# A change to a kernel

A Trainium2 kernel in raw Bass. Each change is traced through the code before it is run; then its result is given, and at the end why.

## The inputs

From the reference program:

~~~python
D_MODEL = 1024
BATCH = 1
SEQ = 256
DEPTH = 1
HEAD_DIM = 64
GRID_W = 64
NA_HEADS = 8
NA_WIN_ROWS = 8
NA_WIN_COLS = 16
NA_QCOL_BLOCK = 16
NA_KCOL_BLOCK = NA_QCOL_BLOCK + NA_WIN_COLS
DIL_CONFIGS = ((128, 1), (512, 4), (2048, 16))
DIL_HEADS_PER_GROUP = 4
DIL_N_GROUPS = len(DIL_CONFIGS)
DIL_QBLOCK = 64
ROT_DIM = HEAD_DIM // 4
ROPE_THETA = 500000.0
NA_WIDTH = NA_HEADS * HEAD_DIM
DIL_WIDTH = DIL_N_GROUPS * DIL_HEADS_PER_GROUP * HEAD_DIM
DIL_OUT_WIDTH = DIL_HEADS_PER_GROUP * HEAD_DIM
IN_WIDTH = 3 * NA_WIDTH + 3 * DIL_WIDTH + 2 * D_MODEL
PEER_HEADS = 8
PEER_NKEYS = 128
PEER_NEXPERTS = PEER_NKEYS * PEER_NKEYS
PEER_QDIM = 256
PEER_TOPK = 16
PEER_CHUNK = 256
PLE_DIM = 256
RMS_EPS = 1e-6
N_META = 16
EPS = 1e-6
SB_HEADS = 8
SB_HEAD_DIM = D_MODEL // 16
SB_WIDTH = SB_HEADS * SB_HEAD_DIM
SB_BLOCK = 128
GLA_HEADS = 4
GLA_DV = D_MODEL // 8
GLA_DK = GLA_DV // 2
GLA_WIDTH = GLA_HEADS * GLA_DV
GLA_KW = GLA_HEADS * GLA_DK
GLA_GATE_RANK = 16
def setup_inputs(seed=0):
    out = dict(first_inputs(seed))
    for name, value in second_inputs(seed + 1).items():
        if name != "x":
            out[name + "_2"] = value
    return out
def setup_inputs(seed=0):
    import zlib
    import numpy as np
    out = dict(_drawn_inputs(seed))
    spreads = {}
    factors = {'qk_norm_dil': 2.736,
     'norm_ple': 3.172,
     'b_gate_up_2': 2.716,
     'sb_norm_g_2': 9.507,
     'gla_norm_g_2': 16.177,
     'norm2_g_2': 9.083,
     'norm_f_g_2': 8.279}
    for name, (base, spread) in spreads.items():
        noise = np.random.default_rng([zlib.crc32(name.encode()), seed]).standard_normal(out[name].shape)
        drawn = base * np.exp(spread * noise) if base else spread * noise
        out[name] = jnp.asarray(drawn.astype(out[name].dtype))
    for name, factor in factors.items():
        out[name] = (out[name] * factor).astype(out[name].dtype)
    return out
~~~

## The kernel

This version passes the check below. Parts that the changes do not touch are left out, as marked.

~~~python
from contextlib import ExitStack
import numpy as np
import concourse.bass as bass
from concourse import mybir
F32 = mybir.dt.float32
F32R = mybir.dt.float32r
U32 = mybir.dt.uint32
ALU = mybir.AluOpType
ACT = mybir.ActivationFunctionType
AX = mybir.AxisListType
P = 128
D = 1024
DC = D // P
TILES = 2
SEQ = TILES * P
EPS = 1e-6
NEG = -1e30
META = 16
HEAD = 64
# ... lines 20 to 27 stand in the diff
PAIRS = QK_HEADS // 2
V_COLS = (NA_HEADS + DIL_HEADS) * HEAD
SB_HEADS = 8
GLA_HEADS, GLA_DK, GLA_DV = 4, 64, 128
RANK = 16
GLA_TAU = 16.0
LEVELS = 8
# ... lines 35 to 41 stand in the diff
PE_SLOTS = tuple(s for s in range(RING) if s not in DVE_SLOTS)
PHASES = 4
PAIR_HEADS = 2
PICKS = PEER_HEADS // PAIR_HEADS
PICK_ITERS = ITERS // PICKS
WSLOTS = 4
UNIT = 2048
HALF = UNIT // 2
# ... lines 50 to 62 left out
SIG_AT = PAIRS * SEQ + TILES * V_COLS
_at = 0
CONST = {}
for _name, _n in (("ident", P), ("decay", (LEVELS + 2) * P), ("pairs", LEVELS * P), ("later", P), ("ones", P),
                  ("causal", P), ("causal_neg", P), ("iota", TOPK), ("rope", TILES * 2 * ROT_HALF),
                  ("na_cols", GRID_W), ("decay_meta", META)):
# ... lines 69 to 71 left out
def constants():
# ... lines 73 to 82 left out
        half = 1 << (level - 1)
# ... lines 84 to 110 left out
    dil = np.where(seen, 0.0, NEG).astype(np.float32).reshape(TILES, P, DIL_GROUPS * SEQ)
    return c, np.ascontiguousarray(dil.transpose(1, 0, 2))
def build(nc, a, out):
    ctx = ExitStack()
    with ctx:
        def sb(name, shape, dt=F32):
            return ctx.enter_context(nc.sbuf_tensor(name, [P, *shape], dt))
        sems = {}
        def sem(name):
            if name not in sems:
                sems[name] = ctx.enter_context(nc.semaphore(name))
            return sems[name]
        with ExitStack() as early:
# ... lines 124 to 126 left out
            hT_high = sb_early("hT_high", [DC, SEQ])
            hT_low = sb_early("hT_low", [DC, SEQ])
# ... lines 129 to 131 left out
        ring = sb("ring", [RING, 2 * D])
        query2T = sb("query2T", [PEER_HEADS, P])
        sbk = sb("sbk", [4, META + SEQ])
        sbv = sb("sbv", [3, 512])
        gv = sb("gv", [512])
        state = sb("state", [2, GLA_DV])
        diag = sb("diag", [RING, P])
        pick_tmp = sb("pick_tmp", [13 * PAIR_HEADS * TOPK + 1024 + PAIR_HEADS])
        wring = sb("wring", [WSLOTS, UNIT])
        work = sb("work", [7168])
        X = sb("X", [TILES, D])
        hn = sb("hn", [TILES, D])
        hT = sb("hT", [DC, META + SEQ])
        const = sb("const", [N_CONST])
        gain = sb("gain", [1, D])
        head_gain = sb("head_gain", [2, 512])
        gain_col = sb("gain_col", [3, DC])
        keys1 = sb("keys1", [2, KEYS])
        keys2 = sb("keys2", [PEER_HEADS, KEYS])
        pT = sb("pT", [2, SEQ])
        w_lr = sb("w_lr", [DC, RANK])
        w_gu = sb("w_gu", [GLA_HEADS * GLA_DK])
        eidx = sb("eidx", [TILES, SLOTS], U32)
        gates = sb("gates", [TILES, SLOTS])
        slot_idx = sb("slot_idx", [RING], U32)
        dot = sb("dot", [RING])
        act_dot = sb("act_dot", [RING])
        weight = sb("weight", [len(DVE_SLOTS)])
# ... lines 160 to 166 stand in the diff
            lo, hi = CONST[name]
            return const[0:rows, lo:hi]
        ident = cst("ident")
        decay = cst("decay")
        pairs = cst("pairs").rearrange("p (l t) -> p l t", l=LEVELS)
        zeros = decay[:, 0:P]
        flat = ring[:, :, :].rearrange("p a b -> p (a b)")
        def cut(base, at, *shape):
            n = int(np.prod(shape))
            v = base[:, at:at + n]
# ... lines 177 to 181 left out
        qkT = cut(flat, 0, PAIRS, SEQ)
        val = cut(flat, PAIRS * SEQ, TILES, V_COLS)
        sig = cut(flat, SIG_AT, TILES, 2 * D)
        na_bias = cut(flat, 11776, NA_HEADS, 6 * GRID_W)
        dil_mask = cut(flat, 14848, TILES, DIL_GROUPS * SEQ)
# ... lines 187 to 195 left out
        qpT = cut(work, 0, 2 * PEER_HEADS, SEQ)
        tk = {n: cut(pick_tmp, PAIR_HEADS * TOPK * k, PAIR_HEADS, TOPK)
              for k, n in enumerate(("v1", "v2", "i1f", "i2f", "sc", "pos", "pa", "pb", "ia", "ib", "i1", "i2", "exp"))}
        at = len(tk) * PAIR_HEADS * TOPK
        cand = cut(pick_tmp, at, PAIR_HEADS, TOPK * TOPK)
        cand_gone = cut(pick_tmp, at + 512, PAIR_HEADS, TOPK * TOPK)
        top_sum = cut(pick_tmp, at + 1024, PAIR_HEADS)
        keys_gone = cut(pick_tmp, at, 2 * PAIR_HEADS, KEYS)
        onehot = cut(pick_tmp, at, 2, PAIR_HEADS * TOPK * TOPK)
# ... lines 205 to 210 left out
        gkT = cut(work, 4864, 2, META + P)
        lg = cut(work, 5152, 256)
        lrT = cut(work, 5408, META + P)
# ... lines 214 to 240 left out
        def filled(eng, name):
            b, turn = job[name]
            eng.wait_ge(sem(f"bank_filled{b}"), turn + 1)
            return bank[b]
# ... lines 245 to 285 left out
        def block2_steps(t):
# ... lines 287 to 289 left out
            return {0: [("norm_rows", ple), ("norm_cols", ple), *own("pick_keys", 1), ("ple_gate", t, 0)],
                    1: [("ple_gate", t, 1), ("ple_up", t), ("norm_rows", n1)],
                    2: [("norm_cols", n1), ("sbk", t)],
                    3: [*own("pick", 1), ("sbq", t), ("low_rank", t), ("stick_scores", t, 0)],
                    4: [("stick_log", t, 0), ("gla_keys", t), ("gate_up", t)],
                    5: [*own("pick_keys", 2), ("stick_sums", t, 0), *own("pick", 2), ("stick_scores", t, 1), ("sbv", t)],
                    6: [("stick_log", t, 1), ("stick_out", t, 0), ("gv", t)],
                    7: [*own("pick_keys", 3), ("stick_sums", t, 1), *own("pick", 3), ("gr", t)],
# ... lines 298 to 304 left out
                    15: [("pick", 2 + t, 0)]}
        PLAN = [{} for _ in range(PHASES)]
# ... lines 307 to 309 left out
        for g in range(1, PICKS):
            plan(0, {2 * g - 2: [("query1", g)], 2 * g - 1: [("pick_keys", 0, g)], 2 * g: [("pick", 0, g)]})
            plan(3, {3 * g - 2: [("pick_keys", 3, g)], 3 * g - 1: [("pick", 3, g)]})
        for g in range(PICKS):
            plan(0, {2 * g + 7: [("pick_keys", 1, g)], 2 * g + 8: [("pick", 1, g)]})
# ... lines 315 to 326 left out
        def _(pe):
            units = [0]
            def unit():
                n = units[0]
                units[0] += 1
                pe.wait_ge(sem(f"weights_in{n % WSLOTS}"), 16 * (n // WSLOTS + 1))
                return wring[:, n % WSLOTS, :]
            def begun(ins):
                ins.then_inc(sem("unit_begun"), 1)
            def open_bank(name):
                b = place(name)
                n, turn = job[name]
                if turn:
                    pe.wait_ge(sem(f"bank_drained{n}"), turn)
# ... lines 341 to 347 stand in the diff
                    for i in range(n):
# ... lines 349 to 359 stand in the diff
                for c in range(DC):
                    ins = nc.tensor.matmul(b[0:m, lo:lo + n_cols], hT[:, c, cols], wv[:, c, :],
                                           start=(c == 0), stop=(c == DC - 1))
                    if c == 0 and first:
                        begun(ins)
                return ins
            def to_cols(b, w, cols, first=True, at=0):
                m = cols.stop - cols.start
                wv = w.rearrange("p (c n) -> p c n", c=DC)
                for ct in range(2):
                    for c in range(DC):
                        ins = nc.tensor.matmul(b[:, at + ct * m:at + (ct + 1) * m], wv[:, c, ct * P:(ct + 1) * P],
                                               hT[:, c, cols], start=(c == 0), stop=(c == DC - 1))
                        if first and ct == 0 and c == 0:
# ... lines 374 to 380 stand in the diff
                turn_rows(f"mix{t}", X[:, t, :], P)
            def project_in(u):
                unit()
                names = [("in", u // 2, t) for t in range(TILES)]
                if u % 2 == 0:
                    for name in names:
                        open_bank(name)
                lo = 256 * (u % 2)
                for half in range(2):
# ... lines 390 to 396 left out
                    wh, wl = [v[:, k % 2, :].rearrange("p (c n) -> p c n", c=DC // 2) for v in (w_high, w_low)]
                    for t in range(TILES):
# ... lines 399 to 401 left out
                        for i in range(DC // 2):
                            c = half * DC // 2 + i
                            xh, xl = [v[:, c, t * P:(t + 1) * P] for v in (hT_high, hT_low)]
                            for j, (x, w) in enumerate(((xh, wh), (xl, wh), (xh, wl))):
                                ins = nc.tensor.matmul(sums, x, w[:, i, :], start=(c + j == 0), stop=(c + j == DC + 1))
                                if half == 0 and t == 0 and i + j == 0:
                                    begun(ins)
                        if fills_bank(k):
                            fill(ins, names[t])
                        elif t == TILES - 1:
                            ins.then_inc(sem("half_used"), 1)
            def project_gate(g, t, w):
                fill(to_rows(open_bank(("gate", g, t)), 0, w, tile_cols[t], first=(t == 0)), ("gate", g, t))
# ... lines 415 to 417 left out
            for t in range(TILES):
                pe.wait_ge(sem("qk_ready"), t + 1)
                turn_rows(("qkT", t), raw[:, t, :], P, PAIRS)
            for t in range(TILES):
                drained(pe, (("qkT", t), 4))
            def scores(n):
                t, u = divmod(n, ATT_UNITS)
                q_cols = slice(t * P, (t + 1) * P)
# ... lines 426 to 463 left out
            for n in range(TILES * ATT_UNITS):
                turn_probs(n)
                if n % 2 == 0:
                    gate_unit = unit()
# ... lines 468 to 471 left out
            for t in range(TILES):
                pe.wait_ge(sem("attn_ready"), t + 1)
                turn_rows(("attnT", t), attn[t], P, 6)
            for t in range(TILES):
                drained(pe, (("attnT", t), 1))
            for half in range(2):
                w = unit().rearrange("p (c n) -> p c n", c=4)
                for t in range(TILES):
                    b = open_bank(("na", half, t))
                    for c in range(4):
                        ins = nc.tensor.matmul(b[:, :], hT[:, c, tile_cols[t]], w[:, c, :], start=(c == 0), stop=(c == 3))
                        if c == 0 and t == 0:
                            begun(ins)
                    fill(ins, ("na", half, t))
            w = unit().rearrange("p (c n) -> p c n", c=2)
            for t in range(TILES):
                for half in range(2):
                    b = open_bank(("dil", half, t))
                    for c in range(2):
                        ins = nc.tensor.matmul(b[:, :], hT[:, 4 + c, tile_cols[t]], w[:, c, half * 512:(half + 1) * 512],
                                               start=(c == 0), stop=(c == 1))
                        if c == 0 and t == 0 and half == 0:
                            begun(ins)
                    fill(ins, ("dil", half, t))
            for t in range(TILES):
# ... lines 497 to 520 stand in the diff
            def key_scores(phase, g):
                t = PHASE_TILE[phase]
                for half in range(2):
                    b = open_bank(("key", phase, g, half))
                    for i in range(PAIR_HEADS):
                        h = PAIR_HEADS * g + i
                        e = HEAD * half
                        if phase < 2:
# ... lines 529 to 532 left out
                    fill(ins, ("key", phase, g, half))
# ... lines 534 to 541 left out
            def norm_cols(name):
                norm(name)
                drained(pe, (name, 1))
            def ple_gate_(t, half):
                name = ("ple_gate", t, half)
                b = open_bank(name)
                for u in range(2):
                    ins = to_rows(b, 256 * u, unit(), tile_cols[t], first=True)
                fill(ins, name)
            def ple_up(t):
                w = unit().rearrange("p (c n) -> p c n", c=2)
                for half in range(2):
                    b = open_bank(("ple", t, half))
                    for c in range(2):
                        ins = nc.tensor.matmul(b[:, :], pT[:, c, t * P:(t + 1) * P], w[:, c, half * 512:(half + 1) * 512],
                                               start=(c == 0), stop=(c == 1))
                        if c == 0 and half == 0:
                            begun(ins)
                    fill(ins, ("ple", t, half))
            def block2_cols(t):
                return slice(0, META + P) if t == 0 else tile_cols[t]
            def sbk_(t):
                for i in range(2):
                    fill(to_cols(open_bank(("sbk", t, i)), unit(), block2_cols(t)), ("sbk", t, i))
            def sbq_(t):
                b = open_bank(("sbq", t))
# ... lines 568 to 748 left out
            for phase in range(PHASES):
                pe.wait_ge(sem("x_ready"), PHASE_OPEN[phase])
# ... lines 751 to 768 left out
        def _(pool):
            nc.gpsimd.memset(fence[:, :], 0.0).then_inc(sem("fence_set"), 1)
            pool.wait_ge(sem("fence_set"), 1)
            for k in range(N_SPLIT):
                if k < TILES:
                    rows, high, low = rows_parts(k)
                    pool.wait_ge(sem("rows_high"), k + 1)
                    mine = slice(DC // 2, DC)
                    nc.gpsimd.tensor_tensor(low[:, mine], rows[:, mine], high[:, mine].bitcast(F32), ALU.subtract).then_inc(sem("rows_low_pool"), 1)
# ... lines 778 to 788 left out
            nc.gpsimd.tensor_tensor(bias, bias, cols, ALU.add).then_inc(sem("bias_ready"), 1)
# ... lines 790 to 796 left out
            for phase in range(PHASES):
                tile = PHASE_TILE[phase]
                table = a["experts1"] if phase < 2 else a["experts2"]
                for g in range(PICKS):
                    pool.wait_ge(sem("experts_picked"), phase * PICKS + g + 1)
                    first = g * PICK_ITERS
                    if phase == 0 and g == 0:
# ... lines 804 to 806 left out
                        first = 1
# ... lines 808 to 813 left out
        def _(sp):
            def load(n, s, at):
                sp.dma_start(wring[:, s, :], a["weights"][at]).then_inc(sem(f"weights_in{s}"), 16)
            for t in range(TILES):
                sp.dma_start(X[:, t, :], a["x"][t * P:(t + 1) * P, :]).then_inc(sem(f"x_in{t}"), 16)
# ... lines 819 to 837 left out
        def _(act):
# ... lines 839 to 847 left out
            def drain(ins, name):
                s, _ = drain_sem(name)
                ins.then_inc(s, 1)
# ... lines 851 to 859 left out
            def norm(name):
                _, x, rows, cols, n = norm_place(name)
                k = norm_no[name]
                if name in X_STATE:
                    act.wait_ge(sem("x_ready"), X_STATE[name])
                else:
                    act.wait_ge(sem("meta_in"), 16)
                v = stat[0:n, k:k + 1]
                step(nc.scalar.activation(rows, x, ACT.Square, accum_out=v))
                inv_rms(v, D, "inv_rms")
# ... lines 870 to 872 left out
            def turned(name, cols, chunks=DC):
                for half in range(-(-chunks // 4)):
                    b = filled(act, (name, half))
                    n = min(4, chunks - 4 * half)
                    drain(nc.scalar.copy(hT[:, 4 * half:4 * half + n, cols],
                                         b[:, 0:n * P].rearrange("p (c t) -> p c t", c=n)), (name, half))
            tile_cols = [slice(META + t * P, META + (t + 1) * P) for t in range(TILES)]
# ... lines 880 to 884 left out
            for blk in range(5):
                for t in range(TILES):
# ... lines 887 to 890 left out
                    drain(nc.scalar.activation(raw[:, t, blk * 512:(blk + 1) * 512], b[:, :], ACT.Copy,
# ... lines 892 to 905 left out
            for dst, src in small:
                act.dma_start(dst, src).then_inc(sem("small_in"), 16)
            assert SMALL_IN == 16 * len(small)
            for blk in range(5, 8):
                for k in range(ACT_SPLIT + 2 * (blk - 5), min(ACT_SPLIT + 2 * (blk - 4), N_SPLIT)):
                    w, high, _ = weights_half(act, k)
                    nc.scalar.copy(high, w).then_inc(sem("high_ready_act"), 1)
                n = 512 if blk < 7 else 256
                for t in range(TILES):
                    b = filled(act, ("in", blk, t))
                    drain(nc.scalar.activation(val[:, t, (blk - 5) * 512:(blk - 5) * 512 + n], b[:, 0:n], ACT.Copy,
                                               scale=mix_inv[:, t:t + 1]), ("in", blk, t))
            for t in range(TILES):
                for j in range(5):
                    b = filled(act, (("qkT", t), j))
                    drain(nc.scalar.copy(qkT[:, 4 * j:4 * j + 4, t * P:(t + 1) * P],
                                         b[:, :].rearrange("p (c t) -> p c t", c=4)), (("qkT", t), j))
            def probs(n):
# ... lines 924 to 926 left out
                if u < 4:
                    for i in range(2):
                        v = p[:, i * SEQ:(i + 1) * SEQ]
                        ins = nc.scalar.activation(v, v, ACT.Exp, bias=amax[:, 2 * (n % 2) + i:2 * (n % 2) + i + 1],
                                                   accum_out=asum[:, t, na_head(u, i):na_head(u, i) + 1])
                else:
                    ins = nc.scalar.activation(p, p, ACT.Exp, bias=amax[:, 2 * (n % 2):2 * (n % 2) + 1],
# ... lines 934 to 936 left out
            for n in range(TILES * ATT_UNITS):
                t, u = divmod(n, ATT_UNITS)
                for half in range(1 if u < 4 else 2):
# ... lines 940 to 943 left out
                    drain(nc.scalar.copy(probT[:, n % 2, 512 * half:512 * half + w], b[:, 0:w]), (("probT", t, u), half))
# ... lines 945 to 948 left out
                drain(nc.scalar.activation(sig[:, tile, 256 * g:256 * (g + 1)], b[:, 0:256], ACT.Sigmoid,
                                           scale=mix_inv[:, tile:tile + 1]), ("gate", g, tile))
            for t in range(TILES):
                turned(("attnT", t), tile_cols[t], 6)
            act.dma_start(meta_x[0:META, :], a["meta"]).then_inc(sem("meta_in"), 16)
            for t in range(TILES):
                turned(("mergedT", t), tile_cols[t])
            def next_gain(row, last):
                act.wait_ge(sem("rows_normed"), norm_no[last] + 1)
                act.dma_start(gain[:, :, :], a["gain"][row:row + 1].partition_broadcast(P)).then_inc(sem("next_gain_in"), 16)
# ... lines 959 to 967 stand in the diff
            def pick(phase, g):
                act.wait_ge(sem("top_shifted"), PICKS * phase + g + 1)
                nc.scalar.activation(tk["exp"], tk["exp"], ACT.Exp).then_inc(sem("top_exp"), 1)
# ... lines 971 to 977 stand in the diff
            def log_sigmoid(name, rows, dst, signal):
                b = filled(act, name)
                step(nc.scalar.activation(dst, b[0:rows, 0:256], ACT.Abs))
                step(nc.scalar.activation(dst, dst, ACT.Exp, scale=-1.0))
                nc.scalar.activation(dst, dst, ACT.Ln, bias=1.0).then_inc(sem(signal), 1)
            def new_cols(t):
                return (0, META + P) if t == 0 else (META + P, P)
            def sbk_(t):
                at, n = new_cols(t)
                for i in range(2):
                    b = filled(act, ("sbk", t, i))
                    drain(nc.scalar.copy(sbk[:, 2 * i:2 * i + 2, at:at + n],
                                         b[:, 0:2 * n].rearrange("p (c t) -> p c t", c=2)), ("sbk", t, i))
            def sbq_(t):
                b = filled(act, ("sbq", t))
                drain(nc.scalar.mul(sbq, b[:, :].rearrange("p (c t) -> p c t", c=4), HEAD ** -0.5), ("sbq", t))
            def low_rank(t):
                _, n = new_cols(t)
                b = filled(act, ("lr", t))
                act.wait_ge(sem("ones_set"), t + 1)
                drain(nc.scalar.copy(lrT[0:RANK, META + P - n:META + P], b[0:RANK, 0:n]), ("lr", t))
            def gla_keys(t):
                _, n = new_cols(t)
                b = filled(act, ("gk", t))
                drain(nc.scalar.copy(gkT[:, :, META + P - n:META + P], b[:, 0:2 * n].rearrange("p (c t) -> p c t", c=2)), ("gk", t))
                b = filled(act, ("gq", t))
                drain(nc.scalar.mul(gqT, b[:, 0:2 * P].rearrange("p (c t) -> p c t", c=2), GLA_DK ** -0.5), ("gq", t))
            def gate_up(t):
                log_sigmoid(("z", t), P, lg, "log_gate")
                if t == 0:
                    log_sigmoid("z_meta", META, lg_m[0:META, :], "log_gate_meta")
            def token_rows(name, t, dst, dst_meta):
                b = filled(act, (name, t))
                drain(nc.scalar.copy(dst, b[:, :]), (name, t))
                if t == 0:
                    b = filled(act, (name, "meta"))
                    drain(nc.scalar.copy(dst_meta, b[0:META, :]), (name, "meta"))
            def sbv_(t):
                token_rows("sbv", t, sbv[:, 1 + t, :], sbv[0:META, 0, :])
            def gv_(t):
                token_rows("gv", t, gv[:, :], gvm[0:META, :])
# ... lines 1019 to 1035 left out
            def stick_sums(t, hg):
                if hg:
                    act.wait_ge(sem("stick_half"), t + 1)
                for k in reversed(range(t + 2)):
                    n = META if k == 0 else P
                    b = filled(act, ("stick_w", t, hg, k))
                    drain(nc.scalar.activation(sb_a[0:n, k, :], b[0:n, :], ACT.Exp), ("stick_w", t, hg, k))
            def gla_start(t):
                if t == 0:
                    b = filled(act, "decay_meta")
                    drain(nc.scalar.activation(klm, b[:, 0:2 * META].rearrange("p (c t) -> p c t", c=2), ACT.Exp), "decay_meta")
                    b = filled(act, "klast_meta")
                    drain(nc.scalar.copy(klast[0:META, :, :], b[0:META, 0:2 * P].rearrange("p (c t) -> p c t", c=2)), "klast_meta")
            def gla_decay(t, dt):
                if dt:
                    act.wait_ge(sem("gla_qk"), 2 * t + 1)
                for i in range(3):
                    n = min(512, (LEVELS + 2) * P - 512 * i)
                    b = filled(act, ("decay", t, dt, i))
                    drain(nc.scalar.activation(expd[:, 512 * i:512 * i + n], b[:, 0:n], ACT.Exp), ("decay", t, dt, i))
            def gla_heads(t, dt):
                if t == 0:
# ... lines 1058 to 1060 left out
                    drain(nc.scalar.copy(klast[:, dt, :], b[:, 0:P]), ("klast", t, dt))
# ... lines 1062 to 1070 left out
            def query2(t, i):
                b = filled(act, ("query2", t, i))
                drain(nc.scalar.copy(query2T[:, 4 * i:4 * i + 4, :], b[:, :].rearrange("p (c t) -> p c t", c=4)), ("query2", t, i))
# ... lines 1074 to 1093 left out
        def _(dve):
# ... lines 1095 to 1103 left out
            def drain(ins, name):
                s, n = drain_sem(name)
                ins.then_inc(s, 1)
                dve.wait_ge(s, n)
            def norm(name):
                _, x, rows, cols, n = norm_place(name)
                k = norm_no[name]
                dve.wait_ge(sem("inv_rms"), k + 1)
                kind = name if name == "meta" else name[:-1]
                if kind in GAIN_ROW:
                    if kind == "ffn":
                        dve.wait_ge(sem("small_in"), SMALL_IN)
                    else:
                        dve.wait_ge(sem("next_gain_in"), 16 * GAIN_ROW[kind])
                    ins = nc.vector.scalar_tensor_tensor(out=rows, in0=x, scalar=stat[0:n, k:k + 1],
                                                         in1=gain[:, 0, :], op0=ALU.mult, op1=ALU.mult)
                    ins.then_inc(sem("rows_normed"), 1)
                    return
                nc.vector.tensor_scalar(rows, x, stat[0:n, k:k + 1], None, ALU.mult).then_inc(sem("rows_normed"), 1)
            def norm_cols(name):
                _, _, _, cols, n = norm_place(name)
# ... lines 1125 to 1128 left out
                for half in range(2):
                    b = filled(dve, (name, half))
                    drain(nc.vector.tensor_tensor(hT[:, 4 * half:4 * half + 4, cols],
# ... lines 1132 to 1141 left out
            for t in range(TILES):
                norm_cols(f"mix{t}")
                rows, high, low = rows_parts(t)
                nc.vector.tensor_copy(high, rows).then_inc(sem("rows_high"), 1)
                dve.wait_ge(sem("rows_high"), t + 1)
                mine = slice(0, DC // 2)
                nc.vector.tensor_tensor(low[:, mine], rows[:, mine], high[:, mine].bitcast(F32), ALU.subtract).then_inc(sem("rows_low_dve"), 1)
# ... lines 1149 to 1151 left out
            for blk in range(5):
                for k in range(4 * blk + 4, 4 * blk + 8):
                    split(k)
                    t = k - 4 * blk - 6
                    if t >= 0:
                        drained(dve, ("in", blk, t))
                        nc.vector.tensor_reduce(hstat[:, t, 8 * blk:8 * blk + 8], sq.rearrange("p (h d) -> p h d", d=HEAD),
                                                AX.X, ALU.add).then_inc(sem("squares_summed"), 1)
# ... lines 1160 to 1163 left out
            for t in range(TILES):
# ... lines 1165 to 1167 left out
                at = 0
# ... lines 1169 to 1180 left out
                nc.vector.tensor_tensor(x2, p[2], p[3], ALU.add).then_inc(sem("qk_ready"), 1)
# ... lines 1182 to 1193 left out
            for t in range(TILES):
                for u in range(8):
# ... lines 1196 to 1201 left out
                    m = amax[:, 2 * (n % 2):2 * (n % 2) + 2]
                    if u < 4:
# ... lines 1204 to 1206 left out
                        drain(nc.vector.scalar_tensor_tensor(out=pv, in0=b[:, :].rearrange("p (h k) -> p h k", h=2), scalar=HEAD ** -0.5,
                                                             in1=na_bias[:, na_head(u, 0):na_head(u, 1) + 1:2, j * GRID_W:(j + 4) * GRID_W],
                                                             op0=ALU.mult, op1=ALU.add), ("score", t, u, 0))
                        nc.vector.tensor_reduce(m, pv, AX.X, ALU.max, negate=True).then_inc(sem("score_max"), 1)
                    else:
                        for half in range(2):
                            w = 512 if half == 0 else 256
                            c = slice(512 * half, 512 * half + w)
                            b = filled(dve, ("score", t, u, half))
                            drain(nc.vector.scalar_tensor_tensor(out=p[:, c], in0=b[:, 0:w], scalar=HEAD ** -0.5, in1=dil_mask[:, t, c],
                                                                 op0=ALU.mult, op1=ALU.add), ("score", t, u, half))
                        nc.vector.tensor_reduce(m[:, 0:1], p, AX.X, ALU.max, negate=True).then_inc(sem("score_max"), 1)
            divide(1)
            for half in range(2):
                c = slice(512 * half, 512 * half + 512)
                for t in range(TILES):
                    b = filled(dve, ("na", half, t))
                    drain(nc.vector.tensor_tensor(hn[:, t, c], sig[:, t, c], b[:, :], ALU.mult), ("na", half, t))
            for t in range(TILES):
                for half in range(2):
                    c = slice(512 * half, 512 * half + 512)
                    b = filled(dve, ("dil", half, t))
                    g = sig[:, t, D + 512 * half:D + 512 * half + 512]
                    drain(nc.vector.tensor_tensor(g, g, b[:, :], ALU.mult), ("dil", half, t))
# ... lines 1231 to 1243 stand in the diff
                for k, (src, gone, v, i) in enumerate(sources):
                    done[k] = mark(nc.vector.max(v[:, 0:8], src))
                for k, (src, gone, v, i) in enumerate(sources):
                    after(done[k])
                    mark(nc.vector.max_index(i[:, 0:8], v[:, 0:8], src))
                for k, (src, gone, v, i) in enumerate(sources):
                    ins = nc.vector.match_replace(gone, v[:, 0:8], src, -3.0e38)
                    if last_read and last_read[k]:
                        drain(ins, last_read[k])
                    else:
                        done[k] = mark(ins)
                for k, (src, gone, v, i) in enumerate(sources):
                    after(done[k])
                    done[k] = mark(nc.vector.max(v[:, 8:16], gone))
                for k, (src, gone, v, i) in enumerate(sources):
# ... lines 1259 to 1261 left out
            def pick_keys(phase, g):
                sources = []
                for half, (v, ix) in enumerate((("v1", "i1"), ("v2", "i2"))):
                    b = filled(dve, ("key", phase, g, half))
                    for i in range(PAIR_HEADS):
                        sources.append((b[:, i * KEYS:(i + 1) * KEYS], keys_gone[:, 2 * half + i, :], tk[v][:, i, :], u32[ix][:, i, :]))
                top16(sources, [None, ("key", phase, g, 0), None, ("key", phase, g, 1)])
            def pick(phase, g):
                t = PHASE_TILE[phase]
                here = slice(PAIR_HEADS * g * TOPK, PAIR_HEADS * (g + 1) * TOPK)
                pairs_of = lambda v: v.rearrange("p (h k) -> p h k", h=PAIR_HEADS)
                flat_of = lambda v: v.rearrange("p h k -> p (h k)")
                for h in range(PAIR_HEADS):
                    n = mark(nc.vector.tensor_tensor(cand[:, h, :].rearrange("p (a b) -> p a b", a=TOPK),
                                                     tk["v1"][:, h, :].unsqueeze(2).to_broadcast([P, TOPK, TOPK]),
                                                     tk["v2"][:, h, :].unsqueeze(1).to_broadcast([P, TOPK, TOPK]), ALU.add))
                after(n)
                top16([(cand[:, h, :], cand_gone[:, h, :], tk["sc"][:, h, :], u32["pos"][:, h, :]) for h in range(PAIR_HEADS)])
                nc.vector.tensor_tensor(tk["exp"], tk["sc"], tk["sc"][:, :, 0:1].to_broadcast([P, PAIR_HEADS, TOPK]), ALU.subtract) \
                    .then_inc(sem("top_shifted"), 1)
                mark(nc.vector.tensor_single_scalar(u32["pa"], u32["pos"], 4, ALU.logical_shift_right))
                mark(nc.vector.tensor_single_scalar(u32["pb"], u32["pos"], TOPK - 1, ALU.bitwise_and))
                mark(nc.vector.tensor_copy(tk["i1f"], u32["i1"]))
                after(mark(nc.vector.tensor_copy(tk["i2f"], u32["i2"])))
                o = [onehot[:, k, :].rearrange("p (h k a) -> p h k a", h=PAIR_HEADS, k=TOPK) for k in range(2)]
                o3 = [onehot[:, k, :].rearrange("p (h a) -> p h a", a=TOPK) for k in range(2)]
                chosen = (("pa", "i1f", "ia"), ("pb", "i2f", "ib"))
                wide = [P, PAIR_HEADS * TOPK, TOPK]
                n = [mark(nc.vector.tensor_tensor(o3[k], flat_of(u32[place_]).unsqueeze(2).to_broadcast(wide),
                                                  cst("iota").unsqueeze(1).to_broadcast(wide), ALU.is_equal))
                     for k, (place_, _, _) in enumerate(chosen)]
                for k, (_, keys, _) in enumerate(chosen):
                    after(n[k])
                    n[k] = mark(nc.vector.tensor_tensor(o[k], o[k], tk[keys].unsqueeze(2).to_broadcast([P, PAIR_HEADS, TOPK, TOPK]), ALU.mult))
                for k, (_, _, dst) in enumerate(chosen):
                    after(n[k])
                    n[k] = mark(nc.vector.tensor_reduce(flat_of(tk[dst]), o3[k], AX.X, ALU.add))
                after(n[1])
                if phase >= 2:
                    dve.wait_ge(sem("peer_sum"), phase - 1)
                n = mark(nc.vector.scalar_tensor_tensor(out=pairs_of(eidx[:, t, here]), in0=tk["ia"], scalar=float(KEYS), in1=tk["ib"],
                                                        op0=ALU.mult, op1=ALU.add))
                dve.wait_ge(sem("top_exp"), PICKS * phase + g + 1)
                step(nc.vector.tensor_reduce(top_sum, tk["exp"], AX.X, ALU.add))
                step(nc.vector.reciprocal(top_sum, top_sum))
                nc.vector.tensor_tensor(pairs_of(gates[:, t, here]), tk["exp"],
                                        top_sum.unsqueeze(2).to_broadcast([P, PAIR_HEADS, TOPK]), ALU.mult).then_inc(sem("experts_picked"), 1)
# ... lines 1309 to 1314 stand in the diff
                    drained(dve, ("ple_gate", t, half))
                    b = filled(dve, ("ple", t, half))
                    drain(nc.vector.tensor_tensor(ple_gate[:, c], ple_gate[:, c], b[:, :], ALU.mult), ("ple", t, half))
                nc.vector.tensor_tensor(X[:, t, :], X[:, t, :], ple_gate, ALU.add).then_inc(sem("x_ready"), 1)
            def log_sigmoid(name, rows, dst, signal):
                b, _ = job[name]
                z = bank[b]
                drain(nc.vector.scalar_tensor_tensor(out=dst, in0=z[0:rows, 0:256], scalar=0.0, in1=dst, op0=ALU.min, op1=ALU.subtract), name)
                nc.vector.tensor_scalar(dst, dst, 1.0 / GLA_TAU, None, ALU.mult).then_inc(sem(signal), 1)
            def low_rank(t):
                dve.wait_ge(sem("x_ready"), X_STATE[f"n1{t}"])
                nc.vector.memset(lrT[0:32, :], 1.0).then_inc(sem("ones_set"), 1)
            def gate_up(t):
                dve.wait_ge(sem("log_gate"), t + 1)
                log_sigmoid(("z", t), P, lg, "log_decay")
                if t == 0:
                    dve.wait_ge(sem("log_gate_meta"), 1)
                    log_sigmoid("z_meta", META, lg_m[0:META, :], "log_decay_meta")
            def gr(t):
                dve.wait_ge(sem("gr_sigmoid"), t + 1)
                b, _ = job[("gr", t)]
                drain(nc.vector.tensor_tensor(silu, silu, bank[b][:, :], ALU.mult), ("gr", t))
                step(nc.vector.tensor_tensor(silu, silu, head_gain[:, 1, :], ALU.mult))
            def stick_log(t, hg):
                nkb = t + 2
                for k in reversed(range(nkb)):
                    n = META if k == 0 else P
# ... lines 1342 to 1347 left out
                    drain(nc.vector.scalar_tensor_tensor(out=lv, in0=b[0:n, :], scalar=0.0, in1=tmp, op0=ALU.max, op1=ALU.add), ("stick_z", t, hg, k))
# ... lines 1349 to 1358 left out
            def attention_sums(name, t, half):
# ... lines 1360 to 1362 left out
                drain(nc.vector.tensor_copy(o, b[:, :]), (name, t))
# ... lines 1364 to 1369 left out
            def gla_start(t):
                if t == 0:
                    drained(dve, "decay_meta")
                    nc.vector.tensor_tensor(klm, klm, gkT[:, :, 0:META], ALU.mult).then_inc(sem("key_meta"), 1)
                    b = filled(dve, "state_meta")
                    for h in range(GLA_HEADS):
# ... lines 1376 to 1379 left out
                        else:
                            drain(ins, "state_meta")
            def gla_qk(t, dt):
# ... lines 1383 to 1390 left out
                kk = gkT[:, dt, META:META + P]
# ... lines 1392 to 1394 left out
            def gla_heads(t, dt):
                for h in (2 * dt, 2 * dt + 1):
                    if h:
                        dve.wait_ge(sem("gla_weights"), GLA_HEADS * t + h)
                    for half in range(2):
                        b = filled(dve, ("gla_a", t, h, half))
                        ls = slice(4 * half, 4 * half + 4)
                        drain(nc.vector.tensor_tensor(gla_a[:, ls, :], b[:, :].rearrange("p (l t) -> p l t", l=4), pairs[:, ls, :], ALU.mult),
                              ("gla_a", t, h, half))
                    nc.vector.tensor_reduce(gla_w[:, h % 2, :], gla_a.rearrange("p l t -> p t l"), AX.X, ALU.add) \
                        .then_inc(sem("gla_weights"), 1)
            def gla_end(t):
                attention_sums("gla_o", t, 1)
                if t == 0:
                    b = filled(dve, "state0")
                    for h in range(GLA_HEADS):
                        e = HEAD * (h % 2)
                        ins = nc.vector.scalar_tensor_tensor(out=state[e:e + HEAD, h // 2, :], in0=state[e:e + HEAD, h // 2, :],
                                                             scalar=arec[e:e + HEAD, h // 2:h // 2 + 1], in1=b[e:e + HEAD, h * P:(h + 1) * P],
                                                             op0=ALU.mult, op1=ALU.add)
                        if h < GLA_HEADS - 1:
                            step(ins)
                        else:
                            drain(ins, "state0")
            def mixed_rows(t):
                for k, (heads, w, factor) in enumerate(((SB_HEADS, HEAD, head_gain[:, 0, :]), (GLA_HEADS, GLA_DV, silu))):
                    o = hn[:, t, 512 * k:512 * k + 512]
                    ov = o.rearrange("p (h d) -> p h d", h=heads)
                    dve.wait_ge(sem("mix_inv_rms"), 2 * t + k + 1)
                    step(nc.vector.tensor_tensor(ov, ov, hstat[:, k, 0:heads].unsqueeze(2).to_broadcast([P, heads, w]), ALU.mult))
                    nc.vector.tensor_tensor(o, o, factor, ALU.mult).then_inc(sem("mixed"), 1)
            def out2(t, half):
                c = slice(512 * half, 512 * half + 512)
                name = ("out2", half, t)
# ... lines 1429 to 1435 stand in the diff
                     "low_rank": low_rank, "gate_up": gate_up, "gr": gr, "stick_log": stick_log, "stick_out": stick_out,
                     "gla_start": gla_start, "gla_qk": gla_qk, "gla_heads": gla_heads, "gla_end": gla_end,
                     "mixed_rows": mixed_rows, "out2": out2, "final": final}
            def background(steps):
                for name, *where in steps:
                    if name in STEPS:
                        STEPS[name](*where)
            for phase in range(PHASES):
                t = PHASE_TILE[phase]
                for steps, lo, hi in segments(phase):
                    background(steps)
                    with dve.Fori(lo, hi) as i:
                        it = i + phase * ITERS
                        def finish(s):
# ... lines 1450 to 1454 left out
                            else:
# ... lines 1456 to 1458 left out
                                nc.vector.scalar_tensor_tensor(out=X[:, t, :], in0=ring[:, s, D:], scalar=weight[:, n:n + 1], in1=X[:, t, :],
                                                               op0=ALU.mult, op1=ALU.add).then_inc(sem("slot_free_dve"), 1)
                        for s in range(RING):
                            dve.wait_ge(sem(f"row_in{s}"), (it + 1) * 16)
                            u = ring[:, s, 0:D]
                            nc.vector.tensor_tensor_reduce(out=u, in0=u, in1=hn[:, t, :], scale=1.0, scalar=0.0, op0=ALU.mult, op1=ALU.add,
# ... lines 1465 to 1470 left out
                rows = X[:, t, :].rearrange("p (h d) -> p h d", h=2)
                nc.vector.tensor_tensor(rows, rows, acc[:, :, :], ALU.add).then_inc(sem("x_ready"), 1)
            norm("f1")
# ... lines 1474 to 1479 left out
def layout(i):
# ... lines 1481 to 1493 left out
    half = np.arange(P) // GRID_W
    rows = np.arange(6)[None, :, None] + 5 - half[:, None, None]
# ... lines 1496 to 1529 left out
~~~

## The check

Each version is built for the chip and then run in the instruction-level simulator with its race detector on. The run must end, and the outputs must be finite and agree with the reference within bounds. A version can fail by a data race, a semaphore race, a deadlock, NaN or inf, wrong values, a read of memory that it has not written, or a refusal by the build. The simulator fills memory that was never written with NaN and refuses most reads of bytes that still belong to an earlier tile.

## Change 1, to the kernel above

~~~diff
--- before.py
+++ after.py
@@ -20,8 +20,8 @@
 NA_HEADS = 8
 DIL_GROUPS, DIL_SLOTS = 3, 4
 DIL_HEADS = DIL_GROUPS * DIL_SLOTS
-GRID_W, GRID_ROWS = 64, SEQ // 64
-NA_WIN_ROWS, NA_WIN_COLS = 8, 16
+GRID_W = 64
+NA_WIN_COLS = 16
 ROT_HALF = 8
 ROPE_THETA = 500000.0
 QK_HEADS = 2 * NA_HEADS + 2 * DIL_HEADS
@@ -35,7 +35,6 @@
 INTER, LAST = LEVELS, LEVELS + 1
 PEER_HEADS, KEYS, TOPK = 8, 128, 16
 SLOTS = PEER_HEADS * TOPK
-EXPERTS = KEYS * KEYS
 RING = 8
 ITERS = SLOTS // RING
 DVE_SLOTS = (3, 7)
@@ -160,7 +159,8 @@
         fence = sb("fence", [1])
         stat = sb("stat", [32])
         hstat = sb("hstat", [2, QK_HEADS])
-        amax = sb("amax", [16])
+        amax = sb("amax", [4])
+        signal_tmp = sb("signal_tmp", [1])
         asum = sb("asum", [TILES, 16])
         arec = sb("arec", [16])
         def cst(name, rows=P):
@@ -341,7 +341,7 @@
                 return b
             def fill(ins, name):
                 ins.then_inc(sem(f"bank_filled{job[name][0]}"), 1)
-            def turn_rows(name, src, rows, chunks=DC):
+            def turn_rows(name, src, rows, chunks=DC, first=False):
                 for half in range(-(-chunks // 4)):
                     b = open_bank((name, half))
                     n = min(4, chunks - 4 * half)
@@ -349,11 +349,13 @@
                         c = 4 * half + i
                         ins = nc.tensor.transpose(b[:, i * rows:(i + 1) * rows], src[:, c * P:(c + 1) * P],
                                                   ident[0:rows, 0:rows])
+                        if first and c == 0:
+                            begun(ins)
                     fill(ins, (name, half))
-            def norm(name):
+            def norm(name, first=False):
                 _, _, rows, _, n = norm_place(name)
                 pe.wait_ge(sem("rows_normed"), norm_no[name] + 1)
-                turn_rows(name, rows, n)
+                turn_rows(name, rows, n, first=first)
             def to_rows(b, lo, w, cols, n_cols=256, rows=None, first=None):
                 m = cols.stop - cols.start
                 wv = w.rearrange("p (c n) -> p c n", c=DC)
@@ -374,7 +376,6 @@
                             begun(ins)
                 return ins
             tile_cols = [slice(META + t * P, META + (t + 1) * P) for t in range(TILES)]
-            both = slice(META, META + SEQ)
             pe.wait_ge(sem("ident_in"), 16)
             for t in range(TILES):
                 pe.wait_ge(sem(f"x_in{t}"), 16)
@@ -497,24 +498,30 @@
                 pe.wait_ge(sem("merged"), t + 1)
                 turn_rows(("mergedT", t), hn[:, t, :], P)
             out_units = []
+            def out1(t, half):
+                b = open_bank(("out1", half, t))
+                for u in range(2):
+                    if t == 0:
+                        out_units.append(unit())
+                    ins = to_rows(b, 256 * u, out_units[2 * half + u], tile_cols[t], first=(t == u if half == 0 else t * u))
+                fill(ins, ("out1", half, t))
             for t in range(TILES):
                 drained(pe, (("mergedT", t), 1))
-                for half in range(2):
-                    b = open_bank(("out1", half, t))
-                    for u in range(2):
-                        if t == 0:
-                            out_units.append(unit())
-                        ins = to_rows(b, 256 * u, out_units[2 * half + u], tile_cols[t], first=(t == (half + u > 0)))
-                    fill(ins, ("out1", half, t))
+                for half in range(TILES - t):
+                    out1(t, half)
             def query1(g):
-                w = [unit() for _ in range(PAIR_HEADS)]
+                w = []
                 for t in range(TILES):
                     if g == 0:
-                        norm(f"ffn{t}")
+                        if t == 1:
+                            out1(1, 1)
+                        norm(f"ffn{t}", first=(t == 0))
                         drained(pe, (f"ffn{t}", 1))
                     b = open_bank(("query1", g, t))
                     for i in range(PAIR_HEADS):
-                        ins = to_cols(b, w[i], tile_cols[t], first=(t == (i > 0)), at=2 * P * i)
+                        if t == 0:
+                            w.append(unit())
+                        ins = to_cols(b, w[i], tile_cols[t], first=(t == (i > 0 or g == 0)), at=2 * P * i)
                     fill(ins, ("query1", g, t))
                     if t == 0 and g == 0:
                         pick_keys(0, 0)
@@ -959,9 +966,10 @@
             def query1(g):
                 for t in range(TILES):
                     if g == 0:
+                        if t == 1:
+                            pick(0, 0)
+                            norm("ffn1")
                         norm_cols(f"ffn{t}")
-                    if g == 0 and t == 0:
-                        norm("ffn1")
                     b = filled(act, ("query1", g, t))
                     drain(nc.scalar.copy(qpT[:, 4 * g:4 * g + 4, t * P:(t + 1) * P],
                                          b[:, :].rearrange("p (c t) -> p c t", c=4)), ("query1", g, t))
@@ -971,7 +979,6 @@
             norm("ffn0")
             query1(0)
             next_gain(1, "ffn1")
-            pick(0, 0)
             def ple_gate_(t, half):
                 b = filled(act, ("ple_gate", t, half))
                 drain(nc.scalar.activation(ple_gate[:, half * 512:(half + 1) * 512], b[:, :], ACT.Sigmoid), ("ple_gate", t, half))
@@ -1231,13 +1238,16 @@
                     ins = nc.vector.tensor_tensor(hn[:, t, c], hn[:, t, c], g, ALU.add)
                     if half:
                         ins.then_inc(sem("merged"), 1)
-            for t in range(TILES):
-                for half in range(2):
-                    c = slice(512 * half, 512 * half + 512)
-                    b = filled(dve, ("out1", half, t))
-                    drain(nc.vector.tensor_tensor(X[:, t, c], X[:, t, c], b[:, :], ALU.add), ("out1", half, t))
-                nc.vector.tensor_copy(amax[:, 12:13], X[:, t, 0:1]).then_inc(sem("x_ready"), 1)
-                norm(f"ffn{t}")
+            def out1(t, half):
+                c = slice(512 * half, 512 * half + 512)
+                b = filled(dve, ("out1", half, t))
+                drain(nc.vector.tensor_tensor(X[:, t, c], X[:, t, c], b[:, :], ALU.add), ("out1", half, t))
+                if half:
+                    nc.vector.tensor_copy(signal_tmp[:, :], X[:, t, 0:1]).then_inc(sem("x_ready"), 1)
+            out1(0, 0)
+            out1(0, 1)
+            out1(1, 0)
+            norm("ffn0")
             u32 = {n: v.bitcast(U32) for n, v in tk.items()}
             def top16(sources, last_read=None):
                 done = [own[0]] * len(sources)
@@ -1309,6 +1319,8 @@
                 dve.wait_ge(sem("experts_picked"), PICKS * phase + g + 1)
             pick_keys(0, 0)
             pick(0, 0)
+            out1(1, 1)
+            norm("ffn1")
             def ple_up(t):
                 for half in range(2):
                     c = slice(512 * half, 512 * half + 512)
@@ -1429,7 +1441,7 @@
                 b = filled(dve, name)
                 drain(nc.vector.tensor_tensor(X[:, t, c], X[:, t, c], b[:, :], ALU.add), name)
                 if half:
-                    nc.vector.tensor_copy(amax[:, 12:13], X[:, t, 0:1]).then_inc(sem("x_ready"), 1)
+                    nc.vector.tensor_copy(signal_tmp[:, :], X[:, t, 0:1]).then_inc(sem("x_ready"), 1)
             def final(t):
                 norm(f"f{t}")
             STEPS = {"pick_keys": pick_keys, "pick": pick, "norm_rows": norm, "norm_cols": norm_cols, "ple_up": ple_up,
~~~

### Trace

1. The hunks in order.
 - Constants: `GRID_ROWS`, `NA_WIN_ROWS` and `EXPERTS` are removed.
 - SBUF: `amax` goes from 16 to 4 columns; `signal_tmp` [1] is new.
 - PE `turn_rows` and `norm` gain `first`, which puts a `unit_begun` increment on the first transpose.
 - PE: the name `both` is removed.
 - PE out-projection becomes `out1(t, half)`: (0,0), (0,1), (1,0) stay in place, and (1,1) moves into `query1(0)` at t == 1. The flags for `unit_begun` change, and `query1` takes its `wring` units lazily at t == 0.
 - ACT: `pick(0, 0)` and `norm("ffn1")` move to t == 1 of `query1(0)`; the later `pick(0, 0)` goes.
 - DVE: `out1` is split the same way; (1,1) and `norm("ffn1")` come after `pick(0, 0)`.
 - `out2` signals through `signal_tmp`.

2. Names and extents. The printed uses of `amax` are `amax[:, 2 * (n % 2):2 * (n % 2) + 2]`, whose top index is 3, and the bias slices, which go no higher. Four columns suffice. The old column 12 is replaced in both printed places. `signal_tmp[:, :]` is [128, 1] fp32, written by `tensor_copy` from `X[:, t, 0:1]`, which is legal on VectorE; only its semaphore matters, as no printed line reads the column. No printed line uses the removed names; uses inside left-out lines cannot be checked.

3. Does the count of `unit_begun` still protect each `wring` slot? Number the four out units 0 to 3 and the first query units 4 and 5, relative to this point. Unit n reuses the slot of unit n-4, which is free once unit n-3 has begun, that is at relative count n-2. The SP wait itself is left out; the old order took unit 3 with only one begun increment made, so the wait can be no stricter than n-2.
 - out1(0,0): u=0 has `t == u`, true: count 1. u=1 is false.
 - out1(0,1): `t * u` is 0 twice.
 - out1(1,0): u=0 is false; u=1 is true: count 2, after unit 0's last matmul.
 - `norm("ffn0", first=True)`: count 3, after unit 1's last matmul.
 - query1(0), t=0: `t == (i > 0 or g == 0)` is 0 == True, so no increment.
 - out1(1,1): u=1 gives count 4, after unit 2's last matmul.
 - query1(0), t=1: i=0 gives 5, after unit 3; i=1 gives 6, after unit 4's last use.
 Six increments for six units, as before. The Trainium skill's TensorE page states that matmuls start and complete in program order, so an increment attached to one of them covers the earlier reads of SBUF weights.

4. Can PE starve for unit 4 or 5, now that units 2 and 3 are still held? Unit 4 needs count 2, unit 5 needs count 3. Both increments precede `w.append(unit())` in PE order, the third being on the first ffn0 transpose. With units 2, 3, 4, 5 in the four slots nothing overlaps. Unit 6 needs count 4, given inside out1(1,1) before `query1(1)` asks for it; unit 7 needs 5 and unit 8 needs 6. For g > 0 the flag reduces to `t == (i > 0)`: i=0 signals at t=0 and i=1 at t=1, unchanged. The order in which units are taken is also unchanged, so the `weights` rows still match.

5. Does the new interleaving close a cycle between PE, ACT and DVE?
 - DVE out1(0,0), (0,1) give x_ready 1; out1(1,0) needs only a PE fill issued before ffn0.
 - ACT `norm("ffn0")` waits for x_ready, then DVE `norm("ffn0")` for inv_rms, then PE ffn0 for rows_normed.
 - ACT copies ffn0 and query1 tile 0. PE then runs `pick_keys(0, 0)` and DVE drains both key banks.
 - DVE `pick(0, 0)` raises top_shifted and later waits for `top_exp` 1. ACT's next item is exactly `pick(0, 0)`, and its `norm("ffn1")`, which waits for x_ready 2, comes after it. Had that norm stayed ahead of the pick, DVE would never reach out1(1,1); the moved line avoids this.
 - DVE out1(1,1) waits for PE, which issues it after `pick_keys(0, 0)`; x_ready 2, ACT norm, DVE norm, PE ffn1 follow.
 - ACT `next_gain(1, "ffn1")` follows with rows_normed reached.
 No edge points backwards. The PE banks are opened in the order out1, out1, out1, ffn0 twice, query1, key twice, out1(1,1), ffn1 twice, query1. Each earlier occupant is drained by an ACT or DVE item that precedes the need, so any rotation in `place` makes progress.

6. Does out1(1,1) read `hT` after someone overwrote it? It reads `hT[:, c, tile_cols[1]]`, the mergedT copy. ACT's ffn0 copies write `tile_cols[0]`, after a bank filled by transposes behind out1(0, *). The ffn1 copies write `tile_cols[1]` only after `filled(("ffn1", half))`, whose transposes stand behind out1(1,1) on PE. Both write-after-read pairs are ordered.

7. `hn` and `X`. ACT's Square writes the norm's rows for ffn1 after x_ready 2, which follows the out1(1,1) fill, which follows the mergedT transposes. The x_ready 2 `tensor_copy` comes after both halves of tile 1 were drained with `dve.wait_ge(s, n)`, so the engine's own read-after-write is guarded by a semaphore, as the Trainium skill's VectorE page requires. The `gain` row is reloaded only after ffn1's rows_normed.

8. Pool may now see `experts_picked` 1 before out1(1,1) runs, and gathers land in `ring`. Does out1(1,1) or ffn1 touch `ring`? They use `hT`, `wring`, a PSUM bank, `X`, `hn` and `gain`, none of them cut from `flat`. The readers of `sig`, the last printed alias there, finish before the `merged` increments, ahead of mergedT and everything later. Nothing before the phase loops waits for Pool's gathers. `qpT` in `work` has no new overlapping reader either.

9. Definition order: ACT's `pick` is defined between `query1` and the call `query1(0)`; PE's `out1` precedes `query1`; DVE's `out1` precedes both its uses. For `top_exp`, `top_shifted`, `inv_rms` and `rows_normed` the increments keep the same producer and order, so no wait can be met by another increment.

10. Weighing: no step leaves a fault. The riskiest new access is the load of unit 5 into unit 1's slot while out1(1,1) is pending; it is closed by `norm(f"ffn{t}", first=(t == 0))`, behind out1(1,0)'s last matmul. The remaining doubt is a removed name or an `amax` column used in left-out lines. The forecast is a pass.

Verdict before the run: it passes the check (chance of passing: 90 in 100).

### Result

The version passed the check.

## Why change 1 passed

A near version deadlocked:

~~~text
DeadlockException: Deadlock detected!
simulate(): machine quiescent with 17 timeline(s) still parked — deadlock:
  core 0 I-14000: parked on SemWait { wait: SyncWait { sync_type: semaphore, id: 113, ant_name: Some("unit_begun"), wait_mode: sem_ge_reg, wait_value: None, wait_reg: Some("SP_tmp_7171") }, receive_overhead_ns: 0 }
  core 0 I-1537: parked on SemWait { wait: SyncWait { sync_type: semaphore, id: 121, ant_name: Some("weights_in3"), wait_mode: sem_ge_imm, wait_value: Some(128), wait_reg: None }, receive_overhead_ns: 12 }
[cut]
~~~

From that version to this one:

~~~diff
--- before.py
+++ after.py
@@ -511,5 +511,5 @@
                     out1(t, half)
             def query1(g):
-                w = [unit() for _ in range(PAIR_HEADS)]
+                w = []
                 for t in range(TILES):
                     if g == 0:
@@ -520,4 +520,6 @@
                     b = open_bank(("query1", g, t))
                     for i in range(PAIR_HEADS):
+                        if t == 0:
+                            w.append(unit())
                         ins = to_cols(b, w[i], tile_cols[t], first=(t == (i > 0 or g == 0)), at=2 * P * i)
                     fill(ins, ("query1", g, t))
~~~

The tightest place is the refill of `wring` when `query1(0)` starts. `out1(1, 1)` is still pending, so relative units 2 and 3 stay in their slots, and unit 5 must take unit 1's slot. That needs the third `unit_begun`: `out1(0, 0)` gives one, `out1(1, 0)` the second, and the first transpose of `norm(f"ffn{t}", first=(t == 0))` the third. In this version `w.append(unit())` stands after that transpose in PE order.

The near version ran `w = [unit() for _ in range(PAIR_HEADS)]` at the head of `query1`, with only two increments made. Its message fits: `weights_in3` at 128 gives 16 * (n // 4 + 1) = 128 with n % 4 = 3, so n = 31. Not every loop is printed, but the widths give the count: the 3840 input columns outside the gates take 15 units of 256, the 2048 gate columns 8, `na` 2 and `dil` 1, which makes 26 units before the out-projection, so 31 is relative unit 5. PE waited for that load, and SP, by its register wait on `unit_begun`, likely for the increment that PE had yet to issue.

The rule comes from the code: an increment that frees a slot must precede, on PE, the wait for that slot's next load.

On a chip. No chip run of this version is shown, and a pass in the simulator leaves that open.

The trace in hindsight. The forecast was right. Steps 3 and 4 decided it: six increments for six units, unit 5 needing count 3, and "Both increments precede `w.append(unit())` in PE order". Recounted, the flags give 1, 2, 3, 4, 5, 6 at the places named. Step 3 inferred the left-out SP wait from the old order, and the near run's stop at unit 31 agrees with it. Steps 2, 5 and 8 could not check removed names, `place` and Pool lines that are not printed; the build settles the names, and the pass settles the others for the simulator only.

To carry over. When a change delays the last use of ring slots, count for each later slot wait which increment frees its slot, and, where the waiting engine itself makes that increment, check that it stands before the wait.
